# Deeper load prefetch in the output projection, and finer-grained waits and interleaving in the channel-mixing stage

A Trainium2 kernel in raw Bass, reviewed for correctness before it was run.

## The reference

~~~python
import jax, jax.numpy as jnp
from jax import lax
import numpy as np
D_MODEL = 1024
BATCH = 1
SEQ = 2048
DEPTH = 1
DEC_BATCH = 8
DEC_SEQ = 16
PAST_LEN = 1024
CHUNK = 64
POOL_WIDTH = D_MODEL // 4
POOL_GROUPS = 4
POOL_GROUP_DIM = POOL_WIDTH // POOL_GROUPS
POOL_WINDOWS = (2, 4, 8, 16)
POOL_HIST = max(POOL_WINDOWS) - 1
ATT_WIDTH = D_MODEL - POOL_WIDTH
HEAD_DIM = 64
N_HEADS = ATT_WIDTH // HEAD_DIM
MIX_WIDTH = POOL_WIDTH + ATT_WIDTH
IN_COLS = POOL_WIDTH + 3 * ATT_WIDTH + N_HEADS
D_FF = 4 * D_MODEL
Q_BLOCK = 128
EPS = 1e-6
FORGET_W_SCALE = 0.1
kernel_name = "hymba_pool_fox_stream_step"
def rms_norm(x):
    xf = x.astype(jnp.float32)
    return (xf * lax.rsqrt(jnp.mean(xf * xf, axis=-1, keepdims=True) + EPS)).astype(x.dtype)
def modulate(x, shift, scale):
    return x * (1 + scale[:, None, :]) + shift[:, None, :]
def pool_mixer(u, hist, pos0, w_pool, pool_scale):
    B, T, _ = u.shape
    z = jnp.concatenate([hist.astype(u.dtype), u], axis=1)
    zf = z.astype(jnp.float32)
    cs = jnp.concatenate([jnp.zeros_like(zf[:, :1]), jnp.cumsum(zf, axis=1)], axis=1)
    pos = (pos0 + jnp.arange(T)).astype(jnp.float32)
    end = POOL_HIST + 1
    uf = u.astype(jnp.float32)
    outs = []
    for g, w in enumerate(POOL_WINDOWS):
        sl = slice(g * POOL_GROUP_DIM, (g + 1) * POOL_GROUP_DIM)
        win_sum = cs[:, end:end + T, sl] - cs[:, end - w:end - w + T, sl]
        count = jnp.minimum(pos + 1.0, float(w))[None, :, None]
        outs.append(win_sum / count - uf[..., sl])
    mixed = jnp.stack(outs, axis=2).astype(u.dtype)
    y = jnp.einsum('btgc,gcd->btgd', mixed, w_pool).reshape(B, T, POOL_WIDTH)
    return y * pool_scale, z[:, -POOL_HIST:]
def fox_block(q, k, v, fq, fk, q_pos, k_pos):
    s = jnp.einsum('bqhd,bkhd->bhqk', q, k, preferred_element_type=jnp.float32) * (HEAD_DIM ** -0.5)
    s = s + jnp.swapaxes(fq, 1, 2)[..., :, None] - jnp.swapaxes(fk, 1, 2)[..., None, :]
    mask = (k_pos[None, :] <= q_pos[:, None])[None, None]
    p = jax.nn.softmax(jnp.where(mask, s, -jnp.inf), axis=-1)
    return jnp.einsum('bhqk,bkhd->bqhd', p.astype(v.dtype), v)
def fox_prompt(q, k, v, F):
    B, T = q.shape[:2]
    nb = T // Q_BLOCK
    qb = q.reshape(B, nb, Q_BLOCK, N_HEADS, HEAD_DIM).swapaxes(0, 1)
    fb = F.reshape(B, nb, Q_BLOCK, N_HEADS).swapaxes(0, 1)
    pb = jnp.arange(T).reshape(nb, Q_BLOCK)
    k_pos = jnp.arange(T)
    out = lax.map(lambda a: fox_block(a[0], k, v, a[1], F, a[2], k_pos), (qb, fb, pb))
    return out.swapaxes(0, 1).reshape(B, T, N_HEADS, HEAD_DIM)
def trunk_layer(x, c, pool_hist, past_k, past_v, past_logf, pos0,
                w_mod, b_mod, w_in, b_f, q_gain, k_gain, w_pool, pool_scale, w_out, w_up, w_down):
    B, T, _ = x.shape
    mod = jax.nn.silu(c) @ w_mod + b_mod
    sh1, sc1, g1, sh2, sc2, g2 = jnp.split(mod, 6, axis=-1)
    h = modulate(rms_norm(x), sh1, sc1)
    proj = h @ w_in
    u = proj[..., :POOL_WIDTH]
    o = POOL_WIDTH
    q = proj[..., o:o + ATT_WIDTH].reshape(B, T, N_HEADS, HEAD_DIM)
    k = proj[..., o + ATT_WIDTH:o + 2 * ATT_WIDTH].reshape(B, T, N_HEADS, HEAD_DIM)
    v = proj[..., o + 2 * ATT_WIDTH:o + 3 * ATT_WIDTH].reshape(B, T, N_HEADS, HEAD_DIM)
    f_logit = proj[..., o + 3 * ATT_WIDTH:]
    q = rms_norm(q) * q_gain
    k = rms_norm(k) * k_gain
    logf = jax.nn.log_sigmoid(f_logit.astype(jnp.float32) + b_f.astype(jnp.float32))
    pool_y, pool_state = pool_mixer(u, pool_hist, pos0, w_pool, pool_scale)
    if past_k is None:
        att = fox_prompt(q, k, v, jnp.cumsum(logf, axis=1))
    else:
        P = past_k.shape[1]
        k_all = jnp.concatenate([past_k.astype(k.dtype), k], axis=1)
        v_all = jnp.concatenate([past_v.astype(v.dtype), v], axis=1)
        F_all = jnp.cumsum(jnp.concatenate([past_logf.astype(jnp.float32), logf], axis=1), axis=1)
        att = fox_block(q, k_all, v_all, F_all[:, P:], F_all, P + jnp.arange(T), jnp.arange(P + T))
    mix = jnp.concatenate([pool_y, att.reshape(B, T, ATT_WIDTH)], axis=-1)
    x = x + g1[:, None, :] * (mix @ w_out)
    h2 = modulate(rms_norm(x), sh2, sc2)
    ff = jnp.square(jax.nn.relu(h2 @ w_up)) @ w_down
    x = x + g2[:, None, :] * ff
    return x, k, v, logf.astype(x.dtype), pool_state
def setup_inputs(seed: int = 0) -> dict:
    key = jax.random.key(seed)
    ks = jax.random.split(key, 20)
    f32 = jnp.float32
    def nrm(k, shape, s=1.0):
        return s * jax.random.normal(k, shape, f32)
    head_bias = jnp.linspace(1.0, 7.0, N_HEADS, dtype=f32)
    w_in = nrm(ks[10], (DEPTH, D_MODEL, IN_COLS), D_MODEL ** -0.5)
    w_in = w_in.at[..., POOL_WIDTH + 3 * ATT_WIDTH:].multiply(FORGET_W_SCALE)
    b_f = head_bias[None, :] + nrm(ks[11], (DEPTH, N_HEADS), 0.1)
    cache_logf = jax.nn.log_sigmoid(head_bias + nrm(ks[6], (DEPTH, DEC_BATCH, PAST_LEN, N_HEADS), 0.3))
    return {
        'x_prompt': nrm(ks[0], (BATCH, SEQ, D_MODEL)),
        'x_sample': nrm(ks[1], (DEC_BATCH, DEC_SEQ, D_MODEL)),
        'c_prompt': nrm(ks[2], (BATCH, D_MODEL)),
        'c_sample': nrm(ks[3], (DEC_BATCH, D_MODEL)),
        'cache_k': nrm(ks[4], (DEPTH, DEC_BATCH, PAST_LEN, N_HEADS, HEAD_DIM)),
        'cache_v': nrm(ks[5], (DEPTH, DEC_BATCH, PAST_LEN, N_HEADS, HEAD_DIM)),
        'cache_logf': cache_logf,
        'cache_pool': nrm(ks[7], (DEPTH, DEC_BATCH, POOL_HIST, POOL_WIDTH)),
        'w_mod': nrm(ks[8], (DEPTH, D_MODEL, 6 * D_MODEL), 0.5 * D_MODEL ** -0.5),
        'b_mod': nrm(ks[9], (DEPTH, 6 * D_MODEL), 0.02),
        'w_in': w_in,
        'b_f': b_f,
        'q_gain': 1.0 + nrm(ks[12], (DEPTH, HEAD_DIM), 0.02),
        'k_gain': 1.0 + nrm(ks[13], (DEPTH, HEAD_DIM), 0.02),
        'w_pool': nrm(ks[14], (DEPTH, POOL_GROUPS, POOL_GROUP_DIM, POOL_GROUP_DIM), POOL_GROUP_DIM ** -0.5),
        'pool_scale': 1.0 + nrm(ks[15], (DEPTH, POOL_WIDTH), 0.02),
        'w_out': nrm(ks[16], (DEPTH, MIX_WIDTH, D_MODEL), MIX_WIDTH ** -0.5),
        'w_up': nrm(ks[17], (DEPTH, D_MODEL, D_FF), D_MODEL ** -0.5),
        'w_down': nrm(ks[18], (DEPTH, D_FF, D_MODEL), D_FF ** -0.5),
    }
def reference(x_prompt, x_sample, c_prompt, c_sample, cache_k, cache_v, cache_logf, cache_pool,
              w_mod, b_mod, w_in, b_f, q_gain, k_gain, w_pool, pool_scale, w_out, w_up, w_down):
    y_prompt, y_sample = x_prompt, x_sample
    k_p, v_p, f_p, p_p = [], [], [], []
    k_s, v_s, f_s, p_s = [], [], [], []
    past = cache_k.shape[2]
    pool_zero = jnp.zeros((x_prompt.shape[0], POOL_HIST, POOL_WIDTH), x_prompt.dtype)
    for l in range(DEPTH):
        wts = (w_mod[l], b_mod[l], w_in[l], b_f[l], q_gain[l], k_gain[l],
               w_pool[l], pool_scale[l], w_out[l], w_up[l], w_down[l])
        y_prompt, kl, vl, fl, pl = trunk_layer(y_prompt, c_prompt, pool_zero, None, None, None, 0, *wts)
        k_p.append(kl); v_p.append(vl); f_p.append(fl); p_p.append(pl)
        y_sample, kl, vl, fl, pl = trunk_layer(y_sample, c_sample, cache_pool[l], cache_k[l], cache_v[l],
                                               cache_logf[l], past, *wts)
        k_s.append(kl); v_s.append(vl); f_s.append(fl); p_s.append(pl)
    return (y_prompt, y_sample,
            jnp.stack(k_p), jnp.stack(v_p), jnp.stack(f_p), jnp.stack(p_p),
            jnp.stack(k_s), jnp.stack(v_s), jnp.stack(f_s), jnp.stack(p_s))
_drawn_inputs = setup_inputs
def setup_inputs(seed=0):
    import zlib
    import numpy as np
    out = dict(_drawn_inputs(seed))
    spreads = {}
    factors = {}
    for name, (base, spread) in spreads.items():
        noise = np.random.default_rng([zlib.crc32(name.encode()), seed]).standard_normal(out[name].shape)
        drawn = base * np.exp(spread * noise) if base else spread * noise
        out[name] = __import__('jax').numpy.asarray(drawn.astype(out[name].dtype))
    for name, factor in factors.items():
        out[name] = (out[name] * factor).astype(out[name].dtype)
    return out
~~~

## The kernel before

This version passed the check below.

Parts that the change does not touch are left out, as marked.

~~~python
import concourse.bass as bass
from concourse import mybir
from contextlib import ExitStack
F32 = mybir.dt.float32
F32R = mybir.dt.float32r
ALU = mybir.AluOpType
ACT = mybir.ActivationFunctionType
AX_X = mybir.AxisListType.X
P = 128
D = 1024
KT = D // P
SEQ = 2048
STREAMS = 8
NEW = 16
PAST = 1024
ROWS = SEQ + STREAMS * NEW
QT = SEQ // P
HEADS = 12
HD = 64
ATT = HEADS * HD
POOL = 256
HIST = 15
IN_COLS = POOL + 3 * ATT + HEADS
FF = 4096
EPS = 1e-6
BLOCKS = 4
# ... lines 27 to 29 left out
def tiles_before(b):
    return 0 if isinstance(b, int) and b == 0 else b * TILES + 1
def blocks(eng, body):
    body(0, 1)
    with eng.Fori(1, BLOCKS - 1) as b:
# ... lines 35 to 40 left out
def modulation(nc, t, sems):
    C = 1 + STREAMS
    NG, W, CT = 3, 512, 4
    DEPTH = 3
    with ExitStack() as ctx:
        sb = lambda name, shape, dt=F32: ctx.enter_context(nc.sbuf_tensor(name, shape, dt))
# ... lines 47 to 53 left out
        ps_c = ctx.enter_context(nc.psum_tensor("m_psc", [P, KT, C], F32))
        ps = [ctx.enter_context(nc.psum_tensor(f"m_ps{i}", [P, W], F32)) for i in range(NG)]
# ... lines 56 to 101 left out
        def _(dve):
            dve.wait_ge(e_ready, 1)
            dve.tensor_scalar(e[:], e[:], 1.0, None, ALU.add).then_inc(chained, 1)
            dve.wait_ge(chained, 1)
            dve.reciprocal(e[:], e[:]).then_inc(chained, 1)
# ... lines 107 to 133 left out
HG = 6
QKV_W = HG * HD
UF_W = POOL + HEADS
CHUNKS = [("q", 0), ("q", 1), ("k", 0), ("k", 1), ("v", 0), ("v", 1), ("uf", 0)]
NCH = len(CHUNKS)
UF = NCH - 1
# ... lines 140 to 156 left out
def block_steps(b, following):
    R = n_tiles(b)
# ... lines 159 to 171 left out
def projection(nc, t, sems):
    with ExitStack() as ctx:
        sb = lambda name, shape, dt=F32: ctx.enter_context(nc.sbuf_tensor(name, shape, dt))
# ... lines 175 to 190 left out
        CONSTS = 2 * (1 + STREAMS) + 3
# ... lines 192 to 198 left out
        ps_x = [ctx.enter_context(nc.psum_tensor(f"p_psx{i}", [P, KT, P], F32)) for i in range(2)]
        ps_m = [ctx.enter_context(nc.psum_tensor(f"p_psm{i}", [P, 512], F32)) for i in range(4)]
# ... lines 201 to 231 left out
        def _(sp):
# ... lines 233 to 240 left out
            sp.dma_start(bf[:], t["b_f"].broadcast_to([P, HEADS])).then_inc(consts_in, 16)
            def load_x(b, r):
                s = tile_slot(b, r)
                if x_tile_taken(b, r):
# ... lines 245 to 247 left out
                else:
                    src = t["x_prompt"][0, bass.ds(prompt_row(b, r), P), :]
                sp.dma_start(x[:, s, :], src).then_inc(x_in[s], 16)
            def load_weights(b, c):
                s = w_slot(c)
# ... lines 253 to 262 left out
            def store(b, c, r):
# ... lines 264 to 268 left out
                if kind == "uf":
                    for part in (slice(0, POOL // 2), slice(POOL // 2, POOL)):
                        sp.dma_start(t["u"][rows, part], nat[:, s, part]).then_inc(stored[s], 16)
                    return
                heads, cols = slice(half * HG, (half + 1) * HG), slice(half * QKV_W, (half + 1) * QKV_W)
# ... lines 274 to 385 left out
        def _(dve):
# ... lines 387 to 439 left out
            dve.wait_ge(consts_in, 16 * CONSTS)
            dve.tensor_scalar(gain["q"][:], gain["q"][:], HD ** -0.5, None, ALU.mult).then_inc(consts_ready, 1)
            dve.wait_ge(consts_ready, 2)
            split_weights(0, 0)
# ... lines 444 to 459 left out
            dve.wait_ge(staged, NCH * (QT + 1))
            dve.tensor_scalar(fa[:], fz[:], -1.0, None, ALU.mult).then_inc(f_chain, 1)
            dve.wait_ge(f_chain, 1)
            dve.tensor_tensor(fa[:], fz[:], fa[:], ALU.max).then_inc(f_chain, 1)
# ... lines 464 to 500 left out
def pooling(nc, t, sems):
    L = HIST + SEQ
    SL = HIST + NEW
    WINDOWS = (2, 4, 8, 16)
    KEYS = PAST + NEW
    GD = POOL // len(WINDOWS)
    with ExitStack() as ctx:
        sb = lambda name, shape, dt=F32: ctx.enter_context(nc.sbuf_tensor(name, shape, dt))
# ... lines 509 to 527 left out
        ps = [ctx.enter_context(nc.psum_tensor(f"o_ps{i}", [P, 4 * P], F32)) for i in range(8)]
# ... lines 529 to 540 left out
        def _(sp):
# ... lines 542 to 545 left out
            for g in range(len(WINDOWS)):
                part = slice(GD * (g % 2), GD * (g % 2) + GD)
                sp.dma_start(w[part, g // 2, part], t["w_pool"][0, g]).then_inc(w_in, 16)
            sp.dma_start(pscale[:], t["pool_scale"][0].rearrange("(a p) -> p a", p=P),
                         allow_slow_non_contiguous=True).then_inc(w_in, 16)
# ... lines 551 to 630 left out
        def _(dve):
# ... lines 632 to 637 left out
            for n, (kind, half, g) in enumerate(turns):
# ... lines 639 to 651 left out
                sign = -1.0 if kind in ("lf", "lc") else 1.0
                dve.tensor_scalar(dst, src, sign, None, ALU.mult).then_inc(out_of_bank, 1)
            dve.wait_ge(out_of_bank, len(turns))
            dve.wait_ge(ready, 2 + HIST)
# ... lines 656 to 689 left out
QB = 4
NB = QT // QB
WIDE = 512
PIECE = 1024
def wait_past(eng, sem, value):
    if not isinstance(value, int) or value > 0:
        eng.wait_ge(sem, value)
def pairs(eng, body):
    n = HEADS // 2
    body(0, False)
# ... lines 700 to 702 left out
SLOTS = sum(QB * (b + 1) for b in range(NB))
PAIR = 2 * SLOTS
LEAD = 21
TURNS_OF = [(b, kt) for b in range(NB) for kt in range(QB * (b + 1))]
CHUNKS_OF = [(i, c) for i in range(QT) for c in range(i // QB + 1)]
EXPS = sum(1 if (i + 1) * P <= PIECE else 2 for i in range(QT))
def exps_before(i):
    return sum(1 if (n + 1) * P <= PIECE else 2 for n in range(i))
def block_start(b):
    return QB * b * (b + 1) // 2
def row_ends(idx):
# ... lines 714 to 770 left out
def prompt_attention(nc, t, sems):
    with ExitStack() as ctx:
        sb = lambda name, shape, dt=F32: ctx.enter_context(nc.sbuf_tensor(name, shape, dt))
# ... lines 774 to 798 left out
        ps_s = [ctx.enter_context(nc.psum_tensor(f"a_pss{i}", [P, WIDE], F32)) for i in range(2)]
        ps_t = [ctx.enter_context(nc.psum_tensor(f"a_pst{i}", [P, QB * P], F32)) for i in range(2)]
        ps_o = [ctx.enter_context(nc.psum_tensor(f"a_pso{i}", [P, QB * P], F32)) for i in range(2)]
        ps_x = ctx.enter_context(nc.psum_tensor("a_psx", [P, QB * P], F32))
        ps_y = ctx.enter_context(nc.psum_tensor("a_psy", [P, QB * P], F32))
        names = ("waited rows_in v_in0 v_in1 bias_in0 bias_in1 swapped0 swapped1 made consts ready rows_turned "
                 "prepared scored chunk_out exped turned hi_ready lo_ready valued inv_chain inv2_ready "
                 "inv_turned invT_ready spread_ready divisors rest_ready summed divided stored0 stored1").split()
        S = {n: sems("a_" + n) for n in names}
# ... lines 808 to 821 left out
        def _(sp):
            def load_rows(j, head):
                h = head_no(j, head)
                wait_past(sp, S["rows_turned"], 8 * h)
                for to, name in ((rows_q, "q"), (rows_k, "k")):
                    src = t[name + "_split"][0:SEQ, bass.ds(h, 1), :].rearrange("(n p) o d -> p (n o) d", p=P)
                    sp.dma_start(to[:], src.bitcast(F32)).then_inc(S["rows_in"], 16)
            def load_bias(j, head):
                h, e = head_no(j, head), parity(head)
                wait_past(sp, S["chunk_out"], SLOTS * (h - 1))
                sp.dma_start(bias[e][:], t["nF_p"][bass.ds(h, 1), :].broadcast_to([P, SEQ])).then_inc(bias_in[e], 16)
            def load_v(j, head):
                h, e = head_no(j, head), parity(head)
                wait_past(sp, S["valued"], SLOTS * (h - 1))
                src = t["v_split"][0:SEQ, bass.ds(h, 1), :].rearrange("(n p) o d -> p (n o) d", p=P)
                sp.dma_start(v[e][:].bitcast(F32), src.bitcast(F32)).then_inc(v_in[e], 16)
            def swap(j, head):
                h, e = head_no(j, head), parity(head)
# ... lines 840 to 901 left out
        def _(act):
            def prepare(j, head, g):
# ... lines 904 to 908 left out
                if g == 4:
                    wait_past(act, swapped[e], 32 * pair_of(j, head))
                act.activation(to[:, cols], ps_y[:], ACT.Copy).then_inc(S["prepared"], 1)
            def exponential(j, idx, piece):
                i, c = CHUNKS_OF[idx % SLOTS]
# ... lines 914 to 918 left out
            def high(j, idx):
# ... lines 920 to 923 left out
                act.activation(pT_hi[idx % 4][:, a:], ps_t[idx % 2][:, a:], ACT.Copy).then_inc(S["hi_ready"], 1)
            def step(j, what, n, g):
                if what == "prepare":
                    prepare(j, n, g)
# ... lines 928 to 949 left out
        def _(dve):
            def score(j, idx):
# ... lines 952 to 961 left out
                dve.wait_ge(S["scored"], n + 1)
                dve.sem_inc(S["waited"], 1)
                x0, x1 = c * WIDE, min((c + 1) * WIDE, (i + 1) * P)
                dve.tensor_tensor_reduce(out=probs[b][:, i % QB, x0:x1], in0=ps_s[idx % 2][:, 0:x1 - x0],
# ... lines 966 to 968 left out
            def low(j, idx):
# ... lines 970 to 972 left out
                dve.tensor_tensor(pT_lo[idx % 4][:, a:], ps_t[idx % 2][:, a:], pT_hi[idx % 4][:, a:].bitcast(F32),
                                  ALU.subtract).then_inc(S["lo_ready"], 1)
            def step(j, what, n, _):
                if what == "score":
                    score(j, n)
# ... lines 978 to 1015 left out
        def _(pe):
# ... lines 1017 to 1049 left out
            def values(j, idx):
# ... lines 1051 to 1062 left out
                pe.matmul(o[:, a:], v[e][:, kt, :], pT_lo[idx % 4][:, a:], start=False, stop=final).then_inc(S["valued"], 1)
            def step(j, what, n, g):
                if what == "prepare":
                    prepare(j, n, g)
# ... lines 1067 to 1082 left out
            def body(j, last):
                for what, n, g in attention_steps(j, last):
                    step(j, what, n, g)
            pe.wait_ge(S["consts"], 2 * QB + 1)
            pe.wait_ge(S["ready"], 4)
            for what, n, g in lead_in():
                step(0, what, n, g)
            pairs(pe, body)
def stream_attention(nc, t, sems):
    PAIRS = HG // 2
    CT = PAST // P
    KEYS = PAST + NEW
    R = HG * NEW
    PR = 2 * NEW
    GROUPS = 2 * STREAMS
    with ExitStack() as ctx:
        sb = lambda name, shape, dt=F32: ctx.enter_context(nc.sbuf_tensor(name, shape, dt))
# ... lines 1100 to 1119 left out
        ps_k = [ctx.enter_context(nc.psum_tensor(f"s_psk{i}", [P, 4 * P], F32)) for i in range(2)]
        ps_s = ctx.enter_context(nc.psum_tensor("s_pss", [P, 3 * 512], F32))
        ps_p = [ctx.enter_context(nc.psum_tensor(f"s_psp{i}", [P, 4, P], F32)) for i in range(2)]
        ps_o = ctx.enter_context(nc.psum_tensor("s_pso", [P, 512], F32))
        names = ("waited new_in mask_in k_in0 k_in1 v_in0 v_in1 bias_in0 bias_in1 made consts qd_zero turned0 out0 "
                 "k_turned kT_act kT_dve now_ready scored bias_ready least exped inv_ready p_turned p_act p_dve "
                 "valued o_ready o_turned spread stored").split()
        S = {n: sems("s_" + n) for n in names}
        k_in, v_in, bias_in = ([S[f"{n}_in{i}"] for i in range(2)] for n in ("k", "v", "bias"))
        def groups(eng, body):
            body(0)
            with eng.Fori(1, STREAMS) as b:
                body(b)
        block = ctx.enter_context(nc.Block())
        @block.sync
        def _(sp):
# ... lines 1136 to 1140 left out
            def body(b):
                for s in range(2):
                    g = 2 * b + s
                    cols = slice(s * QKV_W, (s + 1) * QKV_W)
                    wait_past(sp, S["k_turned"], 6 * (g - 1))
                    src = t["cache_k"][0, bass.ds(b, 1), :, s * HG:(s + 1) * HG, :]
                    sp.dma_start(k_rows[:, s], src.rearrange("o (n p) h d -> p (o n) (h d)", p=P)).then_inc(k_in[s], 16)
                    wait_past(sp, S["least"], g - 1)
                    for m in range(HG):
# ... lines 1150 to 1152 left out
                    wait_past(sp, S["valued"], g - 1)
                    src = t["cache_v"][0, bass.ds(b, 1), :, s * HG:(s + 1) * HG, :]
                    sp.dma_start(v_rows[:, s], src.rearrange("o (n p) h d -> p (o n) (h d)", p=P)).then_inc(v_in[s], 16)
                    sp.dma_start(v_new[:, s], t["v_s"][bass.ds(b * NEW, NEW), cols]).then_inc(v_in[s], 16)
            groups(sp, body)
            sp.wait_ge(S["spread"], GROUPS)
# ... lines 1159 to 1209 left out
        def _(dve):
            def keys(g, b, s):
                wait_past(dve, S["scored"], g - 1)
                a = slice(PAIRS * s, PAIRS * (s + 1))
                dve.tensor_copy(q_now[s][:], qd[:, a, bass.ds(b, 1), :].rearrange("p a o r -> p a (o r)"))
                dve.tensor_copy(k_now[s][:], kn[:, a, bass.ds(b * NEW, NEW)]).then_inc(S["now_ready"], 1)
# ... lines 1216 to 1218 left out
            def soft(g, s):
                dve.wait_ge(S["scored"], g + 1)
                dve.wait_ge(S["bias_ready"], g + 1)
                wait_past(dve, S["p_turned"], 3 * (g - 1))
                dve.sem_inc(S["waited"], 1)
                dve.tensor_tensor_reduce(out=probs[:, s, :], in0=ps_s[0:R, 0:KEYS], in1=bias[:, s, :], scale=-1.0,
                                         scalar=3e38, op0=ALU.add, op1=ALU.min, accum_out=nmax[:, s:s + 1]
# ... lines 1226 to 1232 left out
            def spread(g, b, s):
                dve.wait_ge(S["o_turned"], g + 1)
                src = ps_o[:, P:P + R].rearrange("p (a h q) -> p a h q", a=PAIRS, h=2)
                a = slice(PAIRS * s, PAIRS * (s + 1))
                for h in range(2):
                    part = slice(HD * h, HD * h + HD)
                    last = dve.tensor_copy(mix[part, a, bass.ds(b, 1), :].rearrange("p a o q -> p a (o q)"),
                                           src[part, :, h, :])
                last.then_inc(S["spread"], 1)
            for n in range(2):
                for half in range(2):
                    m = 2 * n + half
                    dve.wait_ge(S["turned0"], m + 1)
                    a = slice(PAIRS * half, PAIRS * (half + 1))
                    bank = ps_k[m % 2][:, 0:PAIRS * P].rearrange("p (a b r) -> p a b r", a=PAIRS, b=STREAMS)
                    if n == 0:
                        if half == 0:
                            dve.wait_ge(S["qd_zero"], 1)
                        for h in range(2):
                            part = slice(HD * h, HD * h + HD)
                            last = dve.tensor_copy(qd[part, a, :, NEW * h:NEW * (h + 1)], bank[part])
                    else:
                        last = dve.tensor_copy(kn[:, a, :].rearrange("p a (b r) -> p a b r", b=STREAMS), bank)
# ... lines 1256 to 1271 left out
        def _(pe):
            def keys(g, b, s):
                pe.wait_ge(k_in[s], 16 * (b + 1))
                for u in range(6):
                    a, part = u // 2, u % 2
                    wait_past(pe, S["kT_dve" if part else "kT_act"], 3 * g + a)
                    for i in range(4):
                        last = pe.transpose(ps_k[part][:, P * i:P * i + P],
                                            k_rows[:, s, 4 * part + i, P * a:P * a + P], ident[:])
                    last.then_inc(S["k_turned"], 1)
            def scores(g, s):
# ... lines 1283 to 1345 left out
def out_projection(nc, t, sems):
    N = QT + 1
    HALVES, W = 2, 512
    with ExitStack() as ctx:
        sb = lambda name, shape, dt=F32: ctx.enter_context(nc.sbuf_tensor(name, shape, dt))
# ... lines 1351 to 1368 left out
        ps_o = [ctx.enter_context(nc.psum_tensor(f"out_pso{i}", [P, D], F32)) for i in range(2)]
        ps_t = [ctx.enter_context(nc.psum_tensor(f"out_pst{i}", [P, KT, P], F32)) for i in range(2)]
        waited = sems("out_waited")
        consts_in, eps_ready = sems("out_consts_in"), sems("out_eps_ready")
        ident0, ident_ready = sems("out_ident0"), sems("out_ident_ready")
# ... lines 1374 to 1382 left out
        hT_stored = [sems(f"out_hT_stored{i}") for i in range(2)]
        def number(i, k):
            return 2 * i + k
        def uses(i, k):
            return i + k // 2
        def rows(i, k):
            n = number(i, k)
            return slice(n * P, (n + 1) * P) if isinstance(n, int) else bass.ds(n * P, P)
        def exists(i, k):
            return not isinstance(i, int) or number(i, k) < N
        def which(i, k):
            return 1 if isinstance(i, int) and number(i, k) == N - 1 else 0
        def over_tiles(eng, step):
            for k in range(2):
                step(0, k)
            with eng.Fori(1, N // 2 - 1) as i:
                for k in range(2):
                    step(i, k)
            for k in range(3):
                step(N // 2 - 1, k)
        block = ctx.enter_context(nc.Block())
        @block.sync
        def _(sp):
            def load_mix(i, k):
                wait_past(sp, m_ready, number(i, k) - 1)
                src = t["mixT"].rearrange("(k p) r -> p k r", p=P)
                sp.dma_start(m[k % 2][:], src[:, :, rows(i, k)]).then_inc(m_in[k % 2], 16)
            def load_x(i, k):
                wait_past(sp, x2_ready, number(i, k) - 1)
                if which(i, k):
                    src = t["x_sample"].rearrange("b n d -> (b n) d")
                else:
                    src = t["x_prompt"][0, rows(i, k), :]
                sp.dma_start(x[:, k % 2, :], src).then_inc(x_in[k % 2], 16)
            def store_x2(i, k):
                sp.wait_ge(x2_ready, number(i, k) + 1)
                sp.dma_start(t["x2"][rows(i, k), :], x2[:, k % 2, :]).then_inc(x2_stored[k % 2], 16)
            def store_hT(i, k):
                sp.wait_ge(hT_ready, number(i, k) + 1)
                sp.sem_inc(waited, 1)
                for name, part in (("h2T_hi", hT_hi), ("h2T_lo", hT_lo)):
                    dst = t[name].rearrange("(k p) r -> p k r", p=P).bitcast(F32)
                    sp.dma_start(dst[:, :, rows(i, k)], part[k % 2][:].bitcast(F32)).then_inc(hT_stored[k % 2], 16)
            load_mix(0, 0)
            for k in range(2):
                sp.dma_start(w_raw[:, k, :], t["w_out"][0, k * P:(k + 1) * P, :]).then_inc(w_in[k], 16)
            load_x(0, 0)
            load_mix(0, 1)
            for k in range(2, KT):
                sp.wait_ge(w_ready, k - 1)
                sp.dma_start(w_raw[:, k % 2, :], t["w_out"][0, k * P:(k + 1) * P, :]).then_inc(w_in[k % 2], 16)
            for to, col in ((gate, 2 * D), (scale, 4 * D), (shift, 3 * D)):
                sp.dma_start(to[:, 0, :], t["mod"][0:1, col:col + D].broadcast_to([P, D])).then_inc(consts_in, 16)
                for s in range(STREAMS):
                    sp.dma_start(to[NEW * s:NEW * (s + 1), 1, :],
                                 t["mod"][1 + s:2 + s, col:col + D].broadcast_to([NEW, D])).then_inc(consts_in, 16)
            load_x(0, 1)
            store_x2(0, 0)
            def step(i, k):
                if exists(i, k + 2):
                    load_mix(i, k + 2)
                    load_x(i, k + 2)
                if exists(i, k + 1):
                    store_x2(i, k + 1)
                store_hT(i, k)
            over_tiles(sp, step)
            for s in range(2):
                tiles = (N + 1 - s) // 2
                sp.wait_ge(x2_stored[s], 16 * tiles)
                sp.wait_ge(hT_stored[s], 32 * tiles)
        @block.gpsimd
        def _(pool):
            pool.memset(ident[:], 0.0).then_inc(ident0, 1)
            pool.wait_ge(ident0, 1)
            pool.affine_select(out=ident[:], in_=ident[:], compare_op=ALU.not_equal, fill=1.0, base=0,
                               pattern=[[-1, P]], channel_multiplier=1).then_inc(ident_ready, 1)
        @block.scalar
        def _(act):
# ... lines 1461 to 1483 left out
            norm(0, 0)
            def step(i, k):
                if exists(i, k + 2):
                    split_mix(i, k + 2)
                if exists(i, k + 1):
                    norm(i, k + 1)
                transposed(i, k)
            over_tiles(act, step)
        @block.vector
        def _(dve):
# ... lines 1494 to 1529 left out
            norm(0, 0)
            def step(i, k):
                if exists(i, k + 2):
                    split_mix(i, k + 2)
                if exists(i, k + 1):
                    residual(i, k + 1)
                    norm(i, k + 1)
                transposed(i, k)
            over_tiles(dve, step)
        @block.tensor
        def _(pe):
            def project(i, k):
# ... lines 1542 to 1544 left out
                for c in range(KT):
                    if isinstance(i, int) and n == 0:
                        pe.wait_ge(w_ready, c + 1)
                    for j, (a, w) in enumerate(((m_hi, w_hi), (m_hi, w_lo), (m_lo, w_hi))):
                        for half in range(HALVES):
                            cols = slice(half * W, (half + 1) * W)
                            last = pe.matmul(ps_o[s][:, cols], a[s][:, c, :], w[:, c, cols],
                                             start=(c == 0 and j == 0), stop=(c == KT - 1 and j == 2))
                last.then_inc(projected, 1)
# ... lines 1554 to 1561 left out
            project(0, 0)
            def step(i, k):
                if exists(i, k + 1):
                    project(i, k + 1)
                transpose(i, k)
            over_tiles(pe, step)
def channel_mixing(nc, t, sems):
    NB, RB = 4, ROWS // 4
    HW = RB // 2
    G = 2
    STEPS = FF // P // G
    PIECES = [(0, P), (P, P), (2 * P, P), (3 * P, RB - 4 * P), (RB - P, P)]
    NPC = len(PIECES)
    USES = STEPS * KT + NPC
    CREDIT = KT + 1
    with ExitStack() as ctx:
        sb = lambda name, shape, dt=F32: ctx.enter_context(nc.sbuf_tensor(name, shape, dt))
        hT = [sb(f"c_hT{i}", [P, KT, RB], F32R) for i in range(2)]
        up_raw = sb("c_up_raw", [P, KT, G * P])
        up_hi = [sb(f"c_up_hi{i}", [P, KT, G * P], F32R) for i in range(2)]
        up_lo = [sb(f"c_up_lo{i}", [P, KT, G * P], F32R) for i in range(2)]
        dn_raw = sb("c_dn_raw", [P, G, D])
        dn_hi = [sb(f"c_dn_hi{i}", [P, G, D], F32R) for i in range(2)]
        dn_lo = [sb(f"c_dn_lo{i}", [P, G, D], F32R) for i in range(2)]
        r = sb("c_relu", [P, G, RB])
        a_hi = [sb(f"c_a_hi{i}", [P, G, RB], F32R) for i in range(2)]
        a_lo = [sb(f"c_a_lo{i}", [P, G, RB], F32R) for i in range(2)]
        ffT = sb("c_ffT", [P, KT, RB])
        x2 = sb("c_x2", [P, NPC, D])
        gated = sb("c_gated", [P, 2, D])
        gate = sb("c_gate", [P, 2, D])
        ident = sb("c_ident", [P, P])
        ps_u = [ctx.enter_context(nc.psum_tensor(f"c_psu{i}", [P, 2, 512], F32)) for i in range(G)]
        ps_d = [ctx.enter_context(nc.psum_tensor(f"c_psd{i}", [P, 2, 512], F32)) for i in range(2)]
        gates_in, ident0, ident_ready = sems("c_gates_in"), sems("c_ident0"), sems("c_ident_ready")
        hT_in, waited = sems("c_hT_in"), sems("c_waited")
        up_in, dn_in = sems("c_up_in"), sems("c_dn_in")
        up_hi_ready, up_ready = sems("c_up_hi_ready"), sems("c_up_ready")
        dn_hi_ready, dn_ready = sems("c_dn_hi_ready"), sems("c_dn_ready")
        up_done = sems("c_up_done")
        relu_done, squared, a_hi_ready = sems("c_relu_done"), sems("c_squared"), sems("c_a_hi_ready")
        a_ready = sems("c_a_ready")
        down_done = sems("c_down_done")
        dn_free = sems("c_dn_free")
        zeroed = sems("c_zeroed")
        ff_transposed, y_ready = sems("c_ff_transposed"), sems("c_y_ready")
        x2_in, y_stored = sems("c_x2_in"), sems("c_y_stored")
        def over_blocks(eng, body):
            with eng.Fori(0, NB - 1) as b:
                body(b, False)
            body(NB - 1, True)
        def over_steps(eng, b, unit):
            with eng.Fori(0, STEPS // 2 - 1) as i:
                for p in range(2):
                    unit(b * STEPS + 2 * i + p, p)
        block = ctx.enter_context(nc.Block())
        @block.sync
        def _(sp):
            def load_hT(b):
                for part, name in ((0, "h2T_hi"), (1, "h2T_lo")):
                    src = t[name].rearrange("(k p) r -> p k r", p=P).bitcast(F32)
                    for k in (slice(0, KT // 2), slice(KT // 2, KT)):
                        cols = slice(b * RB, (b + 1) * RB) if isinstance(b, int) else bass.ds(b * RB, RB)
                        sp.dma_start(hT[part][:, k, :].bitcast(F32), src[:, k, cols]).then_inc(hT_in, 16)
            def load_up(S, s):
                wait_past(sp, up_ready, S)
                cols = slice(s * G * P, (s + 1) * G * P) if isinstance(s, int) else bass.ds(s * G * P, G * P)
                sp.dma_start(up_raw[:], t["w_up"][0].rearrange("(k p) f -> p k f", p=P)[:, :, cols]
                             ).then_inc(up_in, 16)
            def load_down(S, s):
                wait_past(sp, dn_ready, S)
                rws = slice(s * G * P, (s + 1) * G * P) if isinstance(s, int) else bass.ds(s * G * P, G * P)
                sp.dma_start(dn_raw[:], t["w_down"][0][rws, :].rearrange("(g p) d -> p g d", p=P)
                             ).then_inc(dn_in, 16)
            load_up(0, 0)
            load_hT(0)
            sp.dma_start(gate[:, 0, :], t["mod"][0:1, 5 * D:].broadcast_to([P, D])).then_inc(gates_in, 16)
            for s in range(STREAMS):
                sp.dma_start(gate[NEW * s:NEW * (s + 1), 1, :],
# ... lines 1641 to 1643 left out
            def body(b, last):
                with sp.Fori(0, STEPS // 2 - 1) as i:
                    for p in range(2):
                        s = 2 * i + p
# ... lines 1648 to 1660 left out
        def _(pool):
# ... lines 1662 to 1670 left out
            def body(b, last):
# ... lines 1672 to 1681 left out
                if not last:
                    pool.wait_ge(ff_transposed, NPC * (b + 1))
                    pool.sem_inc(waited, 1)
                    pool.memset(ffT[:], 0.0).then_inc(zeroed, 1)
                pool.wait_ge(y_stored, 16 * NPC * (b + 1))
# ... lines 1687 to 1690 left out
        def _(act):
# ... lines 1692 to 1721 left out
            def body(b, last):
                over_steps(act, b, unit)
                S = (b + 1) * STEPS - 2
# ... lines 1725 to 1732 left out
                    for g in range(G):
                        relu_squared(S + 2, 0, g)
            over_blocks(act, body)
        @block.vector
        def _(dve):
            def split_up(S, p):
                dve.wait_ge(up_hi_ready, S + 1)
                dve.tensor_tensor(up_lo[p][:], up_raw[:], up_hi[p][:].bitcast(F32), ALU.subtract).then_inc(up_ready, 1)
            def split_down(S, p):
                dve.wait_ge(dn_hi_ready, S + 1)
                dve.tensor_tensor(dn_lo[p][:], dn_raw[:], dn_hi[p][:].bitcast(F32), ALU.subtract).then_inc(dn_ready, 1)
            def rest(S, p, g):
                dve.wait_ge(a_hi_ready, G * S + g + 1)
                dve.tensor_tensor(a_lo[p][:, g, :], r[:, g, :], a_hi[p][:, g, :].bitcast(F32),
                                  ALU.subtract).then_inc(a_ready, 1)
            def accumulate(b, S):
                for d in range(KT):
                    use = S * KT + b * NPC + d
                    dve.wait_ge(down_done, S * KT + d + 1)
                    if d == 0:
                        dve.wait_ge(zeroed, b + 1)
                    dve.wait_ge(dn_free, use - KT + 1 + CREDIT)
                    out = ffT[:, d, :].rearrange("p (h n) -> p h n", h=2)
                    dve.tensor_tensor(out, out, ps_d[d % 2][:, :, 0:HW], ALU.add).then_inc(dn_free, 1)
            dve.memset(gated[:], 0.0).then_inc(dn_free, CREDIT)
            split_up(0, 0)
            split_up(1, 1)
            split_down(0, 0)
            for g in range(G):
                rest(0, 0, g)
            dve.wait_ge(gates_in, 16 * (1 + STREAMS))
            def body(b, last):
                def unit(S, p):
                    split_up(S + 2, p)
                    rest(S + 1, 1 - p, 0)
                    split_down(S + 1, 1 - p)
                    rest(S + 1, 1 - p, 1)
                    accumulate(b, S)
                over_steps(dve, b, unit)
                S = (b + 1) * STEPS - 2
                if not last:
                    split_up(S + 2, 0)
                rest(S + 1, 1, 0)
                split_down(S + 1, 1)
                rest(S + 1, 1, 1)
                accumulate(b, S)
                if not last:
                    split_up(S + 3, 1)
                accumulate(b, S + 1)
                if not last:
                    split_down(S + 2, 0)
                for q, (off, w) in enumerate(PIECES):
                    dve.wait_ge(ff_transposed, NPC * b + q + 1)
                    if q == 0:
                        dve.wait_ge(x2_in, 16 * NPC * (b + 1))
                    elif q >= 2:
                        dve.wait_ge(y_ready, NPC * b + q - 1)
                    whose = 1 if last and q == NPC - 1 else 0
                    dve.tensor_tensor(gated[0:w, q % 2, :], ps_d[q % 2][0:w].rearrange("p a n -> p (a n)"),
                                      gate[0:w, whose, :], ALU.mult).then_inc(dn_free, 1)
                if not last:
                    for g in range(G):
                        rest(S + 2, 0, g)
            over_blocks(dve, body)
        @block.tensor
        def _(pe):
            def up(S, p, block_start=None):
                pe.wait_ge(up_ready, S + 1)
                if block_start is not None:
                    pe.wait_ge(hT_in, 16 * 4 * (block_start + 1))
                for g in range(G):
                    if not isinstance(S, int) or S > 0:
                        pe.wait_ge(relu_done, G * (S - 1) + g + 1)
                    f = slice(g * P, (g + 1) * P)
                    for k in range(KT):
                        for j, (w, x) in enumerate(((up_hi, hT[0]), (up_hi, hT[1]), (up_lo, hT[0]))):
                            for half in range(2):
                                last = pe.matmul(ps_u[g][:, half, 0:HW], w[p][:, k, f],
                                                 x[:, k, half * HW:(half + 1) * HW],
                                                 start=(k == 0 and j == 0), stop=(k == KT - 1 and j == 2))
                    last.then_inc(up_done, 1)
            def down(b, S, p):
                pe.wait_ge(dn_ready, S + 1)
                pe.wait_ge(a_ready, G * (S + 1))
                for d in range(KT):
                    use = S * KT + b * NPC + d
                    pe.wait_ge(dn_free, use - (0 if d == 0 else 1) + CREDIT)
                    cols = slice(d * P, (d + 1) * P)
                    for g in range(G):
                        for j, (w, a) in enumerate(((dn_hi, a_hi), (dn_hi, a_lo), (dn_lo, a_hi))):
                            for half in range(2):
                                last = pe.matmul(ps_d[d % 2][:, half, 0:HW], w[p][:, g, cols],
                                                 a[p][:, g, half * HW:(half + 1) * HW],
                                                 start=(g == 0 and j == 0), stop=(g == G - 1 and j == 2))
# ... lines 1827 to 1837 left out
            def body(b, last):
# ... lines 1839 to 1842 left out
                S = (b + 1) * STEPS - 2
# ... lines 1844 to 1850 left out
def build(nc, ins, outs):
    t = dict(ins)
    t.update(outs)
    inner = lambda name, shape, dt=F32: nc.dram_tensor(name, shape, dt).ap()
# ... lines 1855 to 1862 left out
    t["x2"] = inner("x2", [ROWS, D])
    t["h2T_hi"] = inner("h2T_hi", [D, ROWS], F32R)
    t["h2T_lo"] = inner("h2T_lo", [D, ROWS], F32R)
    for stage in (modulation, projection, pooling, prompt_attention, stream_attention,
                  out_projection, channel_mixing):
        taken = []
        def sems(name):
            taken.append(nc.alloc_semaphore(name=name))
# ... lines 1871 to 1874 left out
_INS = ["x_prompt", "x_sample", "c_prompt", "c_sample", "cache_k", "cache_v", "cache_logf", "cache_pool",
        "w_mod", "b_mod", "w_in", "b_f", "q_gain", "k_gain", "w_pool", "pool_scale", "w_out", "w_up", "w_down"]
_OUTS = [("y_prompt", (1, 2048, 1024), (1, 2048, 1024)), ("y_sample", (8, 16, 1024), (8, 16, 1024)),
# ... lines 1878 to 1881 left out
def kernel(**inputs):
    import numpy as _np
    import concourse.bacc as _bacc
    from concourse.bass_utils import run_bass_kernel_spmd as _run
    nc = _bacc.Bacc("TRN2", target_bir_lowering=False, num_devices=1)
    arrays, ins, outs = {}, {}, {}
    for name in _INS:
        a = _np.ascontiguousarray(inputs[name])
        arrays[f"in_{name}_dram"] = a
        ins[name] = nc.dram_tensor(f"in_{name}_dram", a.shape, F32, kind="ExternalInput").ap()
    for i, (name, shape, _) in enumerate(_OUTS):
        outs[name] = nc.dram_tensor(f"out_{i}_dram", shape, F32, kind="ExternalOutput").ap()
# ... lines 1894 to 1897 left out
~~~

## The change

The change removes stalls in the last two stages. In `out_projection` the sync engine fetches the mix and residual tiles three ahead instead of two, with one more loop trip peeled so that the tile that comes from `x_sample` is always reached with an integer index. In `channel_mixing` the activation block is loaded in four slices of the contraction dimension, each with its own semaphore, so the first up-projection can start once the first slice has landed. The vector engine now drains three down-projection tiles before its second `rest`, so the tensor engine gets its PSUM banks back sooner.

~~~diff
--- before.py
+++ after.py
@@ -1394,11 +1394,13 @@
             return 1 if isinstance(i, int) and number(i, k) == N - 1 else 0
         def over_tiles(eng, step):
             for k in range(2):
                 step(0, k)
-            with eng.Fori(1, N // 2 - 1) as i:
+            with eng.Fori(1, N // 2 - 2) as i:
                 for k in range(2):
                     step(i, k)
+            for k in range(2):
+                step(N // 2 - 2, k)
             for k in range(3):
                 step(N // 2 - 1, k)
         block = ctx.enter_context(nc.Block())
         @block.sync
@@ -1437,12 +1439,14 @@
                     sp.dma_start(to[NEW * s:NEW * (s + 1), 1, :],
                                  t["mod"][1 + s:2 + s, col:col + D].broadcast_to([NEW, D])).then_inc(consts_in, 16)
             load_x(0, 1)
             store_x2(0, 0)
+            load_mix(0, 2)
+            load_x(0, 2)
             def step(i, k):
-                if exists(i, k + 2):
-                    load_mix(i, k + 2)
-                    load_x(i, k + 2)
+                if exists(i, k + 3):
+                    load_mix(i, k + 3)
+                    load_x(i, k + 3)
                 if exists(i, k + 1):
                     store_x2(i, k + 1)
                 store_hT(i, k)
             over_tiles(sp, step)
@@ -1573,8 +1577,10 @@
     PIECES = [(0, P), (P, P), (2 * P, P), (3 * P, RB - 4 * P), (RB - P, P)]
     NPC = len(PIECES)
     USES = STEPS * KT + NPC
     CREDIT = KT + 1
+    EARLY = 3
+    PARTS = 4
     with ExitStack() as ctx:
         sb = lambda name, shape, dt=F32: ctx.enter_context(nc.sbuf_tensor(name, shape, dt))
         hT = [sb(f"c_hT{i}", [P, KT, RB], F32R) for i in range(2)]
         up_raw = sb("c_up_raw", [P, KT, G * P])
@@ -1593,9 +1599,10 @@
         ident = sb("c_ident", [P, P])
         ps_u = [ctx.enter_context(nc.psum_tensor(f"c_psu{i}", [P, 2, 512], F32)) for i in range(G)]
         ps_d = [ctx.enter_context(nc.psum_tensor(f"c_psd{i}", [P, 2, 512], F32)) for i in range(2)]
         gates_in, ident0, ident_ready = sems("c_gates_in"), sems("c_ident0"), sems("c_ident_ready")
-        hT_in, waited = sems("c_hT_in"), sems("c_waited")
+        hT_in = [sems(f"c_hT_in{i}") for i in range(PARTS)]
+        waited = sems("c_waited")
         up_in, dn_in = sems("c_up_in"), sems("c_dn_in")
         up_hi_ready, up_ready = sems("c_up_hi_ready"), sems("c_up_ready")
         dn_hi_ready, dn_ready = sems("c_dn_hi_ready"), sems("c_dn_ready")
         up_done = sems("c_up_done")
@@ -1617,13 +1624,13 @@
         block = ctx.enter_context(nc.Block())
         @block.sync
         def _(sp):
             def load_hT(b):
-                for part, name in ((0, "h2T_hi"), (1, "h2T_lo")):
-                    src = t[name].rearrange("(k p) r -> p k r", p=P).bitcast(F32)
-                    for k in (slice(0, KT // 2), slice(KT // 2, KT)):
+                for k in (slice(i, i + KT // PARTS) for i in range(0, KT, KT // PARTS)):
+                    for part, name in ((0, "h2T_hi"), (1, "h2T_lo")):
+                        src = t[name].rearrange("(k p) r -> p k r", p=P).bitcast(F32)
                         cols = slice(b * RB, (b + 1) * RB) if isinstance(b, int) else bass.ds(b * RB, RB)
-                        sp.dma_start(hT[part][:, k, :].bitcast(F32), src[:, k, cols]).then_inc(hT_in, 16)
+                        sp.dma_start(hT[part][:, k, :].bitcast(F32), src[:, k, cols]).then_inc(hT_in[k.start // (KT // PARTS)], 16)
             def load_up(S, s):
                 wait_past(sp, up_ready, S)
                 cols = slice(s * G * P, (s + 1) * G * P) if isinstance(s, int) else bass.ds(s * G * P, G * P)
                 sp.dma_start(up_raw[:], t["w_up"][0].rearrange("(k p) f -> p k f", p=P)[:, :, cols]
@@ -1744,10 +1751,10 @@
             def rest(S, p, g):
                 dve.wait_ge(a_hi_ready, G * S + g + 1)
                 dve.tensor_tensor(a_lo[p][:, g, :], r[:, g, :], a_hi[p][:, g, :].bitcast(F32),
                                   ALU.subtract).then_inc(a_ready, 1)
-            def accumulate(b, S):
-                for d in range(KT):
+            def accumulate(b, S, tiles=range(KT)):
+                for d in tiles:
                     use = S * KT + b * NPC + d
                     dve.wait_ge(down_done, S * KT + d + 1)
                     if d == 0:
                         dve.wait_ge(zeroed, b + 1)
@@ -1765,18 +1772,20 @@
                 def unit(S, p):
                     split_up(S + 2, p)
                     rest(S + 1, 1 - p, 0)
                     split_down(S + 1, 1 - p)
+                    accumulate(b, S, range(0, EARLY))
                     rest(S + 1, 1 - p, 1)
-                    accumulate(b, S)
+                    accumulate(b, S, range(EARLY, KT))
                 over_steps(dve, b, unit)
                 S = (b + 1) * STEPS - 2
                 if not last:
                     split_up(S + 2, 0)
                 rest(S + 1, 1, 0)
                 split_down(S + 1, 1)
+                accumulate(b, S, range(0, EARLY))
                 rest(S + 1, 1, 1)
-                accumulate(b, S)
+                accumulate(b, S, range(EARLY, KT))
                 if not last:
                     split_up(S + 3, 1)
                 accumulate(b, S + 1)
                 if not last:
@@ -1797,15 +1806,15 @@
         @block.tensor
         def _(pe):
             def up(S, p, block_start=None):
                 pe.wait_ge(up_ready, S + 1)
-                if block_start is not None:
-                    pe.wait_ge(hT_in, 16 * 4 * (block_start + 1))
                 for g in range(G):
                     if not isinstance(S, int) or S > 0:
                         pe.wait_ge(relu_done, G * (S - 1) + g + 1)
                     f = slice(g * P, (g + 1) * P)
                     for k in range(KT):
+                        if block_start is not None and g == 0 and k % (KT // PARTS) == 0:
+                            pe.wait_ge(hT_in[k // (KT // PARTS)], 32 * (block_start + 1))
                         for j, (w, x) in enumerate(((up_hi, hT[0]), (up_hi, hT[1]), (up_lo, hT[0]))):
                             for half in range(2):
                                 last = pe.matmul(ps_u[g][:, half, 0:HW], w[p][:, k, f],
                                                  x[:, k, half * HW:(half + 1) * HW],
~~~

## The check

The check is the build for the chip, then a run in the instruction-level simulator with its race detector on. The run must end, and the outputs must be finite and agree with the reference within bounds. The ways it can end:

A. it passes
B. a data race: two accesses to the same memory (SBUF, PSUM or DRAM) that nothing orders, a PSUM bank conflict among them
C. a semaphore race: a wait that different increments can meet, or an increment or clear that is not ordered with a wait and can change what the wait sees
D. deadlock or hang: instructions wait on each other for ever, whether the build finds the cycle, the simulator stops, or the run times out
E. NaN or inf turns up in an output or on the way
F. wrong values: finite, but they differ from the reference by more than the check allows
G. a read of memory that was never written or still holds another tile's data, or an access out of bounds
H. the build refuses the kernel: no space, an operand or instruction that the hardware rules do not allow, or a check of the builder such as low-precision accumulation
I. the chip stops the program with an error

## The review, before the run

**Prefetch order in `out_projection` (deadlock risk).** At step n the sync engine now issues `load_mix(n+3)` and `load_x(n+3)`. Their waits are `m_ready >= n+2` and `x2_ready >= n+2`.
- The first needs tile n+1 split. ACT and DVE do that one step earlier, through `split_mix(i, k + 2)`.
- The second needs `residual(n+1)`, which DVE runs in its step n after `split_mix(n+2)`. The mix tile for that split was issued at sync step n-1, or by the new `load_mix(0, 2)` for n = 0.
- `store_x2(n+1)`, next in the same step, already waited for `x2_ready >= n+2`. No cycle is added.

**Reuse of `m` and `x`.** Tile n still waits for `number - 1`, meaning tile n-2 of the same parity is consumed. Each of `m_in[k % 2]` and `x_in[k % 2]` still has one transfer in flight. The order formerly implied by an earlier store is not needed, because the explicit waits cover the buffers.

**Tile coverage.** N = 17.
- The prelude loads 0, 1, 2 and step 0 loads 3, 4.
- The loop over i = 1..5 loads 5..14, and the peeled i = 6 loads 15, 16.
- i = 7 loads nothing, since `exists(7, 3)` is 17 < 17.
- Tile 16 is reached with integer i = 6, so `which` returns 1 and `x_sample` is read. Without the peel a symbolic i would have indexed `x_prompt` out of range.
- The sync, scalar, vector and tensor engines share `over_tiles`, so they agree on 17 steps. The final store waits (9 and 8 tiles) are unchanged.

**`hT_in` split.** KT // PARTS = 2, so slices start at 0, 2, 4, 6 and index semaphores 0..3. Each slice gets a hi and a lo transfer, 32 per block, matching `32 * (block_start + 1)`. The wait sits before the first matmul of each k pair at g == 0; g == 1 follows in program order. All four waits come before the block's first `up_done`, so a reload ordered by `up_done` cannot mix counts of two blocks. The reload guard is in lines not shown and is unchanged.

**Split `accumulate` (deadlock risk).** DVE now waits for `down_done` of d = 0..2 of step S before `rest(S+1, 1-p, 1)`.
- PE `down(S)` needs `dn_ready >= S+1`, `a_ready >= G*(S+1)` and `dn_free`. All come from earlier DVE work.
- With tiles 0..2 drained PE can finish d = 4. It stops at d = 5 until tile 3 is drained, and that follows `rest(S+1, ., 1)`.
- That `rest` needs `up(S+1)` on PE. It must precede `down(S)`: the earlier version put both rests before any drain, so the opposite order would have stopped it at d = 2.
- `up(S+1)` needs only `split_up(S+1)` and the ReLUs of S. The block tail follows the same argument.

**`ffT` and `zeroed`.** The `d == 0` wait stays in the early part, and later tiles follow in order. The next block's first drain moves earlier, but `zeroed` depends on `ff_transposed`, which DVE has already observed in its pieces loop.

**Counters and banks.** `use` is unchanged, with 8 drains per step and 5 pieces per block. PE at d >= 1 waits for `use - 1 + CREDIT`, so the drain two uses back is complete before the `ps_d` bank is rewritten. The DVE self-wait `use - KT + 1 + CREDIT` still orders successive adds on one `ffT` slice. The order of `a_ready` increments is unchanged, so guards on `r` and `a_lo` keep their meaning.

**Safe in a line each.** SBUF and PSUM shapes do not grow; there are three more semaphores in this stage. DMA slices stay contiguous in 544-element rows. The arithmetic and summation order per output are identical.

**Least trusted.** The early drain before the second `rest` deserves least trust, because the PE and ACT step order lies in lines not shown. The earlier version's own dependencies pin down the part that matters.

Chances: A 91%, B 2%, C 1%, D 3%, E 0.5%, F 1%, G 0.5%, H 0.5%, I 0.5%.

Forecast: A.

## The result

The version passed the check.

## Which parts matter

Each of these was run through the same check:

- the change without its part at lines 1769 to 1778 (from `rest(S + 1, 1 - p, 1)`) of the kernel before: passed the check

## Why

The whole change passed, and so did the change without the interleaved drains (the part at lines 1769 to 1778). The three-deep prefetch and the four `hT_in` semaphores therefore do not need the new drain order to pass. Those two parts were not left out in turn, so for them the argument is from the code.

**The last tile of `out_projection`.** N is 17 and the loop end is exclusive: with the old text, i = 1..6 gives tiles 2..13 and the tail 14..16.
- The new loop runs i = 1..5 and loads up to number 2·5 + 4 = 14. The peeled `step(N // 2 - 2, k)` is i = 6 and loads 15 and 16, so tile 16 is reached with an integer and `which` returns 1.
- A prefetch of three without the peel would make i = 6 a loop value. `which` would then give 0, and the load would ask for rows 2048 to 2175 of a 2048-row `x_prompt` (not run).

**Tile reuse.** `load_mix` waits for `m_ready` and `load_x` for `x2_ready`, each at `number(i, k) - 1`. That counts the same-parity tile two earlier as used, so one load per slot is in flight.
- At sync step n the `x2_ready` wait is for n + 2, which DVE reaches in `residual(n+1)` after `split_mix(n+2)`.
- That split's input was loaded one sync step earlier, or by the new `load_mix(0, 2)` when n = 0. If that line had been left out, sync would wait in step 0 for `x2_ready >= 2`, while DVE would stand in `split_mix(0, 2)` waiting for a tile that sync never issued (not run).

**`hT_in`.** Each of the four slices gets a hi and a lo transfer, 32 per block, and PE waits for `32 * (block_start + 1)`, the full count of both.
- One shared semaphore with rising waits would be unsafe. The DMA page of the Trainium skill says engines finish independently, so a later transfer can fill an earlier one's count (not run).
- The wait stands at `g == 0`; g = 1 follows in PE order. All four waits precede the block's first `up_done`.

**Split drains.** `range(0, EARLY)` and `range(EARLY, KT)` cover 0..7 once, in order.
- PE at d ≥ 1 needs d - 1 of this step's drains. Three drains let it reach d = 4; d = 5 waits for tile 3, which DVE drains after `rest`.
- That `rest` can pass once `up(S+1)` and ACT's work on its output are done, and PE must run `up(S+1)` before `down(S)`. The old kernel placed both rests before any drain, so the other order would have stopped it at d = 2.
- `rest(S+1, …)` still follows all of `accumulate(b, S-1)`, whose `down_done` waits show that PE has finished with that `a_lo` buffer.
- A second range starting one tile late would leave seven drains. PE's next `down` at d = 0 needs eight, and DVE's next drain needs that `down` (not run).

**Not settled.** The guard on reloading `hT`, the `split_mix` and `residual` bodies, and the ACT and PE step order are in lines left out. The pass is the evidence that they fit.

## On a chip

The pass does not show that the change saves time on a chip. Each `hT` transfer is now 128 × 2 × 544 × 4 = 557,056 bytes instead of about 1.1 MB, below the 1 MiB that the DMA page of the Trainium skill advises, with a roughly fixed cost per transfer. No chip run is shown.

## The review in hindsight

The forecast was right. Two steps decided it. The first was counting the tiles through the shortened loop and seeing that the peel exists so that tile 16 meets `which` as an integer. The second was using the earlier passing kernel to fix an order that is not printed: with both rests before any drain, `down(S)` ahead of `up(S+1)` would have stopped at d = 2, so `up(S+1)` must come first.

Its counts check out: 32 per slice and block, PE reaching d = 4 on three drains, nine and eight tiles in the final store waits. It named the early drain as the place of least trust. The run without that part also passed, which shows the rest does not lean on it, but does not show that the place was risky.

One thin spot: for `a_lo` it rested on the unchanged order of `a_ready` increments. The more direct ground is the `down_done` wait inside `accumulate(b, S-1)`, which comes before either `rest` of step S+1 writes the buffer again.

## What to carry to other kernels

When a prefetch grows deeper, count the highest index that the symbolic loop now reaches, and check that any special last tile is still met by peeled code. Check also that the prelude issues the extra tile before any wait that depends on it. When one DMA wait is split into several, give each slice its own semaphore and wait for the full increment of all its transfers, since partial counts do not tell which data has landed. When drains are interleaved with other work, check that the ranges cover every tile once and work out how far the producer gets on the credits given so far.
